# A change to a kernel

A Trainium2 kernel in raw Bass. Each change is traced through the code before it is run; then its result is given, and at the end why.

## The inputs

From the reference program:

~~~python
D_MODEL = 1024
BATCH = 1
SEQ = 128
DEPTH = 2
DEC_BATCH = 1
DEC_SEQ = 256
PAST_LEN = 128
GRID_W = 64
EPS = 1e-6
N_EVEN = (DEPTH + 1) // 2
N_ODD = DEPTH // 2
ML_HEADS = 4
ML_DK = 128
ML_DV = 128
ML_CHUNK = 64
MLA_HEADS = 8
MLA_Q_RANK = 384
MLA_KV_RANK = 256
MLA_NOPE = 64
MLA_ROPE = 32
MLA_V = 64
ATTN_BLOCK = 128
ROPE_BASE = 10000.0
SSD_HEADS = 8
SSD_P = 64
SSD_GROUPS = 2
SSD_N = 128
SSD_CHUNK = 64
GDN_HEADS = 4
GDN_DK = 128
GDN_DV = 128
GDN_CHUNK = 64
CONV_W = 5
MOE_GROUPS = 4
MOE_PER_GROUP = 8
MOE_EXPERTS = MOE_GROUPS * MOE_PER_GROUP
MOE_TOPK = 2
MOE_FF = 256
ML_W = ML_HEADS * ML_DK
MLA_OUT = MLA_HEADS * MLA_V
EVEN_SPLIT = [ML_W, ML_W, ML_HEADS * ML_DV, ML_HEADS * ML_DV, 2 * ML_HEADS, 2 * ML_HEADS,
              MLA_Q_RANK, MLA_KV_RANK, MLA_ROPE]
IN_EVEN = sum(EVEN_SPLIT)
OUT_EVEN = ML_HEADS * ML_DV + MLA_OUT
SSD_W = SSD_HEADS * SSD_P
SSD_BC = SSD_GROUPS * SSD_N
SSD_CONV_CH = SSD_W + 2 * SSD_BC
GDN_W = GDN_HEADS * GDN_DK
~~~

The reference program's inputs, by name, type and shape:

~~~text
x_prompt: float32 [1, 128, 1024]
x_sample: float32 [1, 256, 1024]
c: float32 [1, 1024]
cache_mla_kv: float32 [1, 1, 128, 256]
cache_mla_krope: float32 [1, 1, 128, 32]
state_mlstm_C: float32 [1, 1, 2, 4, 128, 128]
state_mlstm_n: float32 [1, 1, 2, 4, 128]
state_mlstm_m: float32 [1, 1, 2, 4]
state_ssd: float32 [1, 1, 2, 8, 64, 128]
state_gdn: float32 [1, 1, 2, 4, 128, 128]
c_ctx: float32 [1024]
ada_w: float32 [2, 1024, 6144]
ada_b: float32 [2, 6144]
norm_mix: float32 [2, 1024]
norm_ffn: float32 [2, 1024]
w_in_even: float32 [1, 1024, 2736]
ml_i_bias: float32 [1, 2, 4]
ml_f_bias: float32 [1, 2, 4]
ml_norm: float32 [1, 4, 128]
mla_q_norm: float32 [1, 384]
mla_w_uq: float32 [1, 384, 768]
mla_kv_norm: float32 [1, 256]
mla_w_ukv: float32 [1, 256, 1024]
w_out_even: float32 [1, 1024, 1024]
w_in_odd: float32 [1, 1024, 3616]
ssd_conv_w: float32 [1, 5, 1024]
ssd_conv_b: float32 [1, 1024]
ssd_dt_bias: float32 [1, 2, 8]
ssd_A_log: float32 [1, 2, 8]
ssd_D: float32 [1, 8]
ssd_norm: float32 [1, 512]
gdn_conv_w: float32 [1, 5, 1536]
gdn_conv_b: float32 [1, 1536]
gdn_dt_bias: float32 [1, 2, 4]
gdn_A_log: float32 [1, 2, 4]
gdn_norm: float32 [1, 128]
w_out_odd: float32 [1, 1024, 1024]
moe_w_group: float32 [2, 1024, 4]
moe_b_group: float32 [2, 4]
moe_w_expert: float32 [2, 1024, 32]
moe_b_expert: float32 [2, 32]
moe_w_gate: float32 [2, 32, 1024, 256]
moe_w_up: float32 [2, 32, 1024, 256]
moe_w_down: float32 [2, 32, 256, 1024]
norm_final: float32 [1024]
~~~

## The kernel

This version passes the check below. Parts that the changes do not touch are left out, as marked.

~~~python
from contextlib import ExitStack
import numpy as np
import concourse.bass as bass
from concourse import mybir
F32 = mybir.dt.float32
I32 = mybir.dt.int32
U32 = mybir.dt.uint32
ALU = mybir.AluOpType
ACT = mybir.ActivationFunctionType
AX = mybir.AxisListType.X
P = 128
D = 1024
KD = D // P
PROMPT, SAMPLE = 128, 256
T = PROMPT + SAMPLE
TILES = T // P
SEGS = ((0, 0, PROMPT), (1, PROMPT, T))
EPS = 1e-6
NEG = -1e30
ML_H, DK = 4, 128
Q_RANK, KV_RANK, NOPE, ROPE, V_DIM, MLA_H = 384, 256, 64, 32, 64, 8
QK_DIM = NOPE + ROPE
# ... lines 23 to 38 left out
GROUPS, EXPERTS, FF = 4, 32, 256
ROUTES = GROUPS + EXPERTS
# ... lines 41 to 45 left out
C_ID, C_ONE, C_UP, C_LO, C_NUP, C_NLO = (i * P for i in range(6))
# ... lines 47 to 53 left out
def const_table():
    c = np.zeros((P, C_ALL), np.float32)
    row, col = np.arange(P)[:, None], np.arange(P)[None, :]
# ... lines 57 to 179 left out
def build(nc, a, o):
    jobs = plan_jobs()
    job_at = {j: n for n, j in enumerate(jobs)}
# ... lines 183 to 187 left out
    with es:
        sems = {}
        def S(name):
            if name not in sems:
                sems[name] = es.enter_context(nc.semaphore(name))
            return sems[name]
# ... lines 194 to 196 left out
        y_dram = nc.dram_tensor("y_rows", (2 * T, D), F32).ap()
# ... lines 198 to 201 left out
        def bank(*job):
            return psum[:, job_at[job] % BANKS, :]
        def computed(*job):
            n = job_at[job]
            return full[n % BANKS], n // BANKS + 1
# ... lines 207 to 214 stand in the diff
            return ap.rearrange("p (h n) -> p h n", h=h)
        cst = sb("cst", [P, C_ALL])
        ident, ones = cst[:, C_ID:C_ID + P], cst[:, C_ONE:C_ONE + P]
# ... lines 218 to 225 left out
        xT = sb("xT", [P, KD, T])
        hT = sb("hT", [P, KD, T])
        mix = sb("mix", [P, KD, T])
        rB = sb("rB", [P, T])
        ring = sb("ring", [P, RING, SLOT])
        cc = sb("cc", [P, 2, KD])
        sil = sb("sil", [P, KD, 32])
        mod_rows = sb("mod_rows", [P, 512])
        adab = sb("adab", [P, 2, 6, KD])
        gains = sb("gains", [P, 5, KD])
        modT = sb("modT", [P, 2, 6, KD, 2])
        amp = sb("amp", [P, 2, 2, KD, 2])
        rows = sb("rows", [P, P])
        colsT = sb("colsT", [P, P])
        wr = sb("wr", [P, 2, KD, ROUTES])
        br = sb("br", [P, 2, ROUTES])
        route = sb("route", [P, 12, TILES, ROUTES])
        comb = sb("comb", [P, TILES, EXPERTS])
        slots_f = sb("slots_f", [P, 6, 2, TILES])
# ... lines 245 to 255 left out
        alog = sb("alog", [P, 2, 12])
        dskip = sb("dskip", [P, SSD_H])
        mprev0 = sb("mprev0", [P, 8])
        eps = sb("eps", [P, 1])
# ... lines 260 to 263 left out
        arena = sb("arena", [P, room])
        used = [0, 0]
        def carve(n, at=None):
            if at is None:
                at = used[0]
                used[0] += n
            assert at + n <= room, (at, n, room)
            used[1] = max(used[1], at + n)
            return arena[:, at:at + n]
        gu = [carve(2 * KD * FF).rearrange("p (w k f) -> p w k f", w=2, k=KD) for _ in range(2)]
        dn = [carve(2 * D).rearrange("p (j d) -> p j d", j=2) for _ in range(2)]
        base = used[0]
        sg = carve(2 * T).rearrange("p (j t) -> p j t", j=2)
        actT = [carve(2 * T).rearrange("p (j t) -> p j t", j=2) for _ in range(2)]
        used[0] = base
        hrow = [carve(D) for _ in range(2)]
        hg = [carve(KD * CAP).rearrange("p (k s) -> p k s", k=KD) for _ in range(2)]
# ... lines 281 to 287 stand in the diff
        tail = carve(TILES * TAIL).rearrange("p (c n) -> p c n", c=TILES)
# ... lines 289 to 291 left out
        kvpast = carve(KV_RANK)
        base = used[0]
        x_rows = arena[:, base:base + TILES * D].rearrange("p (c d) -> p c d", c=TILES)
# ... lines 295 to 303 left out
        used[0] = base
# ... lines 305 to 316 left out
        used[0] = 0
# ... lines 318 to 321 left out
        spin, sp, lg, cb, tot, ecb, etot, edif, ncb = (
            carve(72).rearrange("p (d c h) -> p d c h", d=2, c=TILES) for _ in range(9))
        beta, edb = (carve(24).rearrange("p (d c h) -> p d c h", d=2, c=TILES) for _ in range(2))
        wA = carve(24)
        base = used[0]
        cin = carve(CONV_TILES * CIN).rearrange("p (i t) -> p i t", i=CONV_TILES)
        used[0] = base
        l2 = carve(8 * COUT).rearrange("p (i t) -> p i t", i=8)
        used[0] = base
# ... lines 331 to 348 left out
        lf = sm(24, 24).rearrange("p (d c h) -> p d c h", d=2, c=TILES)
        tf = sm(48, 24).rearrange("p (d c h) -> p d c h", d=2, c=TILES)
# ... lines 351 to 357 left out
        ms12 = sm(200, 12)
        ms3 = sm(212, 3)
        ms6 = sm(216, 3)
# ... lines 361 to 366 left out
        def every(eng):
            count = {}
            def done(ins, name):
                count[name] = count.get(name, 0) + 1
                ins.then_inc(S(name), 1)
                eng.wait_ge(S(name), count[name])
            def take(ins, *job):
                sem, n = taken(*job)
# ... lines 375 to 381 left out
        def _(sp):
            sp.dma_start(cst[:], a["consts"]).then_inc(S("x_in"), 16)
            for c in range(TILES):
                src = a["x_prompt"][0] if c == 0 else a["x_sample"][0, (c - 1) * P:c * P, :]
                sp.dma_start(x_rows[:, c, :], src).then_inc(S("x_in"), 16)
            with nc.allow_non_contiguous_dma(reason="small vectors"):
                sp.dma_start(cc[:, 0, :], a["c_ctx"].rearrange("(p k) -> p k", k=KD)).then_inc(S("cond_in"), 16)
                sp.dma_start(cc[:, 1, :], a["c"][0].rearrange("(p k) -> p k", k=KD)).then_inc(S("cond_in"), 16)
            ring_full = [S(f"ring{n}_full") for n in range(RING)]
            def load(n):
                kind, what, _ = weights[n]
                slot = ring[:, n % RING, :]
                if (kind, what) == ("out", (1, 0)):
                    sp.wait_ge(S("odd_ms"), 1)
                if n >= RING:
                    sp.wait_ge(*computed(*weights[n - RING][2]))
# ... lines 398 to 411 left out
                else:
# ... lines 413 to 417 left out
                    else:
                        sp.dma_start(dst[:, :, 0:16], w[:, :, DT:DT + 16]).then_inc(ring_full[n % RING], 16)
                        src, dst = w[:, :, GA:GA + 16], dst[:, :, 16:32]
                sp.dma_start(dst, src).then_inc(ring_full[n % RING], 16)
            def h_rows_out(l):
                for c in range(TILES):
                    for half in range(2):
                        sp.wait_ge(*taken("hr", l, c, half))
                    sp.dma_start(h_dram[c * P:(c + 1) * P, :], hrows[:, c, :]).then_inc(S("h_rows_out"), 16)
            def experts(l, dense):
                wg, wu, wd = (a[n][l] for n in ("moe_w_gate", "moe_w_up", "moe_w_down"))
                kind = f"{'dense' if dense else 'gathered'}{l}_"
                per_gu, per_y = (2, 6) if dense else (2, 2)
                def load_expert(e, u):
                    for w, m in ((0, wg), (1, wu)):
                        sp.dma_start(gu[u][:, w], m[bass.ds(e, 1)].rearrange("e (p k) f -> p (e k) f", k=KD))\
                          .then_inc(S(f"{kind}gu{u}_in"), 16)
                    return lambda: sp.dma_start(dn[u], wd[bass.ds(e, 1)].rearrange("e (p j) d -> p (e j) d", j=2))\
# ... lines 436 to 441 stand in the diff
                        sp.wait_ge(S(f"{kind}gu_computed"), e * per_gu - per_gu)
                        down = load_expert(e, u)
                        sp.wait_ge(S(f"{kind}y_computed"), e * per_y - per_y)
                        down()
            def moe(l):
                sp.wait_ge(*x_ready(2 * l + 1))
                if l == 0:
# ... lines 449 to 458 stand in the diff
                load(n)
# ... lines 460 to 464 left out
        def _(pool):
# ... lines 466 to 471 left out
            with nc.allow_non_contiguous_dma(reason="small vectors"):
                for l in range(2):
                    pool.dma_start(adab[:, l], a["ada_b"][l].rearrange("(i p k) -> p i k", i=6, k=KD)).then_inc(S("bias_in"), 16)
                for n, v in enumerate((a["norm_mix"][0], a["norm_mix"][1], a["norm_ffn"][0], a["norm_ffn"][1], a["norm_final"])):
                    pool.dma_start(gains[:, n, :], v.rearrange("(p k) -> p k", k=KD)).then_inc(S("gains_in"), 16)
# ... lines 477 to 510 left out
                pool.wait_ge(S("zeroed"), 1)
# ... lines 512 to 515 left out
                def gathered(l):
# ... lines 517 to 532 left out
                    pool.wait_ge(S("h_rows_out"), 16 * TILES * (l + 1))
                    pool.wait_ge(S("rows_clear"), l + 1)
                    def gather(e, u):
                        nc.gpsimd.tensor_copy(index[0:CAP, u, :], table[0:CAP, bass.ds(e, 1), :].rearrange("p e w -> p (e w)"))\
                            .then_inc(S(f"gathered{l}_index"), 1)
                        carry(e, 0, (S(f"gathered{l}_index"), e + 1))
                        pool.indirect_dma_start(
                            out=hrow[u][0:CAP, :], out_offset=None, in_=h_dram,
                            in_offset=bass.IndirectOffsetOnAxis(ap=index[0:CAP, u, 0:1].bitcast(U32), axis=0),
                            bounds_check=last_token, oob_is_err=False).then_inc(S(f"gathered{l}_hrow{u}_in"), 16)
                    def scatter(e, u):
                        carry(e, 1, (S(f"gathered{l}_sindex"), e + 1), (S(f"gathered{l}_ya"), e + 1),
                              (S(f"gathered{l}_yb"), e + 1))
                        pool.indirect_dma_start(
                            out=y_dram, out_offset=bass.IndirectOffsetOnAxis(ap=sindex[u][0:CAP, :].bitcast(U32), axis=0),
                            in_=yrow[u][0:CAP, :], in_offset=None, bounds_check=last_choice,
                            oob_is_err=False).then_inc(S(f"gathered{l}_yrow{u}_out"), 16)
                    def scatter_index(e, u):
                        nc.gpsimd.tensor_copy(sindex[u][0:CAP, :], table[0:CAP, bass.ds(e, 1), 1:2].rearrange("p e w -> p (e w)"))\
                            .then_inc(S(f"gathered{l}_sindex"), 1)
                    for u in range(2):
                        gather(u, u)
                    for u in range(2):
                        pool.wait_ge(S(f"gathered{l}_turned"), u + 1)
# ... lines 557 to 559 left out
                    with pool.Fori(1, EXPERTS // 2 - 1) as i:
                        for u in range(2):
                            e = i * 2 + u
                            pool.wait_ge(S(f"gathered{l}_turned"), e + 1)
                            gather(e + 2, u)
                            pool.wait_ge(S(f"gathered{l}_yrow{u}_out"), i * 16)
                            scatter_index(e, u)
                            scatter(e, u)
                    for u in range(2):
                        e = EXPERTS - 2 + u
                        pool.wait_ge(S(f"gathered{l}_yrow{u}_out"), 16 * (EXPERTS // 2 - 1))
                        scatter_index(e, u)
# ... lines 572 to 578 stand in the diff
                    pool.wait_ge(*taken("NU", u))
# ... lines 580 to 588 left out
                pool.wait_ge(*x_ready(2))
# ... lines 590 to 598 left out
                for d in range(2):
# ... lines 600 to 602 left out
                    pool.wait_ge(*taken("hT", d))
# ... lines 604 to 606 left out
                for c in range(TILES):
                    pool.wait_ge(S("y_rows"), 2 * (c + 1))
                    dst = o["yp"][0] if c == 0 else o["ys"][0, (c - 1) * P:c * P, :]
                    pool.dma_start(dst, mix[:].rearrange("p k t -> p (k t)")[:, c * D:(c + 1) * D]).then_inc(S("out"), 16)
# ... lines 611 to 616 left out
        def _(pe):
            at = [0]
            mm = nc.tensor.matmul
            def issue(*job):
                assert jobs[at[0]] == job, (jobs[at[0]], job)
                n = at[0]
                at[0] += 1
# ... lines 624 to 631 stand in the diff
            def weight(kind, what):
# ... lines 633 to 636 left out
                pe.wait_ge(S(f"ring{n % RING}_full"), ring_count[n % RING])
# ... lines 638 to 645 stand in the diff
                return slice(c * P, (c + 1) * P)
            pe.wait_ge(S("x_in"), 16 * (TILES + 1))
            for k in range(KD):
                b = issue("xt", k)
                for c in range(TILES):
                    ins = nc.tensor.transpose(b[:, tok(c)], x_rows[:, c, k::KD], ident)
# ... lines 652 to 669 left out
            def beside(*job):
                for one in parts_at.get(job, []):
                    modulate(*one)
            pe.wait_ge(S("silu_c"), 1)
            for l, i in MOD_PARTS[:MODS_FIRST]:
# ... lines 675 to 690 stand in the diff
                width = 512 if n < 5 else IN_EVEN - 5 * 512
                for c in range(TILES):
                    b = issue(name, c)
                    ready(contract(b[:, 0:width], lambda k: hT[:, k, tok(c)], lambda k: w[:, k, 0:width], KD))
# ... lines 695 to 794 left out
            for c in range(TILES):
# ... lines 796 to 802 left out
                for h in range(MLA_H):
# ... lines 804 to 812 left out
                    if h % 2:
                        b = issue("pv", c, h // 2)
                        for g in range(2):
                            hh = h - 1 + g
                            pe.wait_ge(*taken("pT", c, hh))
                            for t, kt in enumerate(tiles):
                                ins = mm(b[64 * g:64 * g + 64, 0:P], vv[:, kt, hh * 64:hh * 64 + 64],
                                         prT[:, (n - 1 + g) % 2, tok(t)], start=(t == 0), stop=(t == len(tiles) - 1))
                        ready(ins)
            def project_out(l):
                w = [weight("out", (l, half)).rearrange("p (k n) -> p k n", k=4) for half in range(2)]
                for m in range(KD):
# ... lines 825 to 835 stand in the diff
                pe.wait_ge(S("chosen"), l + 1)
                for c in range(TILES):
                    for k in range(c + 1):
                        ins = mm(b[:, c * EXPERTS:(c + 1) * EXPERTS], cum01[0] if k == c else ones, comb[:, k, :],
# ... lines 840 to 853 left out
            def gathered(l):
                clear_banks()
                kind = f"gathered{l}_"
                def turn(e, u, i):
                    pe.wait_ge(S(f"{kind}hrow{u}_in"), i * 16 + 16)
# ... lines 859 to 864 left out
                def expert(e, u, i, more):
                    pe.wait_ge(S(f"{kind}hg"), e + 1)
                    pe.wait_ge(S(f"{kind}gu{u}_in"), i * 32 + 32)
# ... lines 868 to 875 left out
                    pe.wait_ge(S(f"{kind}dn{u}_in"), i * 16 + 16)
                    for half in range(2):
                        ins = contract(psum[0:CAP, 4 + 2 * u + half, :], lambda j: act_s[u][:, j, :],
# ... lines 879 to 881 left out
                with pe.Fori(0, EXPERTS // 2 - 1) as i:
                    for u in range(2):
# ... lines 884 to 889 stand in the diff
                    for u in range(2):
                        e = i * 2 + u
                        pe.wait_ge(S(f"{kind}gu{u}_in"), i * 32 + 32)
# ... lines 893 to 898 left out
                        pe.wait_ge(S(f"{kind}dn{u}_in"), i * 16 + 16)
# ... lines 900 to 907 left out
            def moe(l):
# ... lines 909 to 911 left out
# ... lines 912 to 923 stand in the diff
            project_out(0)
# ... lines 925 to 935 stand in the diff
                b = issue("xb", i)
                ready(contract(b[:, 0:T], lambda k: w[:, k, tok(i % 4)], lambda k: hT[:, k, :], KD))
            w = wview(weight("odd", 6))
            for c in range(TILES):
                b = issue("zg", c)
                ready(contract(b, lambda k: hT[:, k, tok(c)], lambda k: w[:, k, :], KD))
# ... lines 942 to 1056 left out
            for f in range(8):
# ... lines 1058 to 1060 left out
                for c in range(TILES):
                    ins = nc.tensor.transpose(b[:, tok(c)], src[:, c, tok(f % 4)], ident)
# ... lines 1063 to 1065 left out
            project_out(1)
# ... lines 1067 to 1073 stand in the diff
                    for k in range(4):
                        ins = nc.tensor.transpose(b[:, tok(k)], hT[:, 4 * half + k, tok(c)], ident)
                    ready(ins)
            assert at[0] == len(jobs)
        @block.scalar
        def _(act):
# ... lines 1080 to 1086 stand in the diff
                act.wait_ge(*computed("mod_rows", l, i))
# ... lines 1088 to 1090 left out
            def beside(*job):
                for name, l, i in parts_at.get(job, []):
                    if name == "mod_rows":
                        mod_row_copy(l, i)
# ... lines 1095 to 1105 stand in the diff
                take(fn(qT[:, h, :], bank("qT", h)[:, 0:T], ACT.Copy, scale=DK ** -0.5), "qT", h)
            for h in range(4):
                act.wait_ge(*computed("kT", h))
                take(fn(kT[:, h, :], bank("kT", h)[:, 0:T], ACT.Copy), "kT", h)
# ... lines 1110 to 1118 stand in the diff
                for h in range(4):
                    ins = fn(ET[:, h * P:(h + 1) * P], mrt[:, h * P:(h + 1) * P], ACT.Exp, bias=rr[:, d, c, h:h + 1])
                ins.then_inc(S("et"), 1)
                act.wait_ge(S("ml_small"), u + 1)
                fn(aexp, mx, ACT.Exp)
                fn(emq, emq, ACT.Exp)
                fn(dec, dec, ACT.Exp)
# ... lines 1126 to 1139 stand in the diff
            for k in range(2):
# ... lines 1141 to 1152 left out
            scale = QK_DIM ** -0.5
            for c in range(TILES):
                nk = P if c == 0 else 3 * P
                def exponentials(h):
# ... lines 1157 to 1161 left out
                    take(fn(pr[:, n % 2, 0:nk], bank("sc", c, h)[:, 0:nk], ACT.Exp, scale=scale,
                            bias=nb[:, n % 2:n % 2 + 1], accum_out=rs[:, n % 2:n % 2 + 1]), "sc", c, h)
                exponentials(0)
                for h in range(MLA_H):
# ... lines 1166 to 1171 left out
                    if h % 2:
                        act.wait_ge(*computed("pv", c, h // 2))
# ... lines 1174 to 1183 stand in the diff
                        act.wait_ge(*computed("hr", l, c, half))
# ... lines 1185 to 1187 left out
            def gathered(l):
                kind = f"gathered{l}_"
# ... lines 1190 to 1193 left out
                def expert(e, u, i, more, first):
# ... lines 1195 to 1202 left out
                    fn(yrow[u][0:CAP, 0:512], psum[0:CAP, 4 + 2 * u, :], ACT.Copy).then_inc(S(f"{kind}ya"), 1)
# ... lines 1204 to 1211 left out
            def dense(l):
                with act.Fori(0, EXPERTS // 2) as i:
                    for u in range(2):
                        e = i * 2 + u
                        for j in range(2):
                            act.wait_ge(S(f"dense{l}_gu_computed"), e * 2 + (j + 1))
                            fn(sg[:, j, :], psum[:, 2 * j, 0:T], ACT.Silu).then_inc(S(f"dense{l}_silu"), 1)
# ... lines 1219 to 1244 left out
            done(fn(l2, conv[:, 8:16, :], ACT.Square), "l2_squares")
# ... lines 1246 to 1263 stand in the diff
                             bias=ncb[:, d, c, first_head + h:first_head + h + 1])
                ins.then_inc(S(name), 1)
            for pair in range(3):
# ... lines 1267 to 1284 left out
                if pair == 0:
                    for d in range(2):
                        act.wait_ge(*computed("hT", d))
# ... lines 1288 to 1294 stand in the diff
            norm(3)
# ... lines 1296 to 1304 left out
        def _(dve):
            done, take = every(dve)
            v = nc.vector
            tt, ts, stt = v.tensor_tensor, v.tensor_scalar, v.scalar_tensor_tensor
# ... lines 1309 to 1316 stand in the diff
            o_(v.memset(kpin[:, 0:NOPE], 0.0))
            for k in range(KD):
                dve.wait_ge(*computed("xt", k))
                take(v.tensor_copy(xT[:, k, :], bank("xt", k)[:, 0:T]), "xt", k)
# ... lines 1321 to 1334 left out
                modulation(l, i)
# ... lines 1336 to 1351 stand in the diff
            for name, dst in (("kN", kN), ("vN", vN)):
# ... lines 1353 to 1364 left out
            done(v.tensor_copy(mln[:, 1].rearrange("p d h -> p (d h)"), colsT[:, 120:128]), "n_start")
# ... lines 1366 to 1374 stand in the diff
            o_(v.tensor_copy(mst[:, 1].rearrange("p d h -> p (d h)"), mprev0[:]))
            o_(v.memset(mst[:, 0], 0.0))
            done(tt(rr, li, bcum, ALU.subtract), "r")
            for u, (d, c) in enumerate(units):
                s = int(c > 0)
                m = mst[:, s, d]
                dve.wait_ge(*computed("R", u))
                if u:
                    dve.wait_ge(S("ml_exps"), u)
                o_(v.tensor_reduce(mxa, heads(bank("R", u), 4), AX, ALU.max))
# ... lines 1385 to 1438 left out
            h12 = hsum.rearrange("p c (h n) -> p (c h) n", h=4)
# ... lines 1440 to 1446 stand in the diff
            dve.wait_ge(*taken("oN", 2))
# ... lines 1448 to 1451 left out
            cq, ck = tail[:, :, CQ0:CQ0 + Q_RANK], tail[:, :, CKV0:CKV0 + KV_RANK]
            sq3 = sqt.rearrange("p (c n) -> p c n", c=TILES)
            o_(tt(sq3, cq, cq, ALU.mult))
# ... lines 1455 to 1461 stand in the diff
            done(tt(ckn, ckn, bc(gkv, 1, [P, TILES, KV_RANK]), ALU.mult), "kv_norm")
# ... lines 1463 to 1482 left out
            scale = QK_DIM ** -0.5
# ... lines 1484 to 1507 left out
            def router(l):
                R = [route[:, n] for n in range(12)]
                sh = [P, TILES, GROUPS]
                def col(n, k=0):
                    return R[10][:, :, n:n + 1] if k == 0 else R[10][:, :, n:n + 1].to_broadcast([P, TILES, k])
# ... lines 1513 to 1517 left out
                def first_max(dst, top, src, n, sc):
                    rk = rank[:, EXPERTS - n:EXPERTS]
                    o_(v.tensor_reduce(col(top), src, AX, ALU.max))
                    o_(tt(dst, src, col(top, n), ALU.is_equal))
                    o_(tt(dst, dst, bc(rk, 1, [P, TILES, n]), ALU.mult))
                    o_(v.tensor_reduce(col(sc), dst, AX, ALU.max))
# ... lines 1524 to 1530 stand in the diff
                def by_group(x):
                    return x.rearrange("p c (g e) -> p c g e", g=GROUPS)
                full4 = [P, TILES, GROUPS, EXPERTS // GROUPS]
                o_(tt(by_group(em), by_group(el), bc(gs, 3, full4), ALU.mult))
                o_(tt(by_group(em), by_group(em), bc(pen, 3, full4), ALU.add))
                o1, o2 = R[5][:, :, 0:EXPERTS], R[6][:, :, 0:EXPERTS]
# ... lines 1537 to 1543 stand in the diff
                prod = R[7][:, :, 0:EXPERTS]
# ... lines 1545 to 1552 left out
                o_(ts(inc, bank("rk", l)[:, 0:TILES * EXPERTS].rearrange("p (c e) -> p c e", c=TILES), CAP + 0.5, None, ALU.is_gt))
                take(v.tensor_reduce(slots_f[:, 5, 0, 0:1], bank("rk", l)[:, TILES * EXPERTS:(TILES + 1) * EXPERTS], AX, ALU.max), "rk", l)
                done(ts(flag[0:1, l:l + 1], slots_f[0:1, 5, 0, 0:1], CAP + 0.5, None, ALU.is_gt), "flag")
                o_(ts(keep, rk, CAP + 0.5, None, ALU.is_le))
                o_(stt(slot, ex, -float(CAP), rk, ALU.mult, ALU.add))
                o_(ts(slot, slot, float(EXPERTS * CAP - 1 - OOB), None, ALU.add))
# ... lines 1559 to 1567 stand in the diff
                o_(tt(col(8), col(7), col(2), ALU.mult))
                for w in range(2):
                    o_(tt(wt[:, w, :], col(7 + w).rearrange("p c n -> p (c n)"), keep[:, w, :], ALU.mult))
                o_(tt(o1, o1, col(7, EXPERTS), ALU.mult))
                o_(tt(o2, o2, col(8, EXPERTS), ALU.mult))
                o_(tt(comb[:], o1, o2, ALU.add))
                o_(tt(comb[:], comb[:], inc, ALU.mult))
            def gathered(l):
                kind = f"gathered{l}_"
                def expert(e, u, i, first):
# ... lines 1578 to 1583 left out
                    v.tensor_copy(yrow[u][0:CAP, 512:D], psum[0:CAP, 5 + 2 * u, :]).then_inc(S(f"{kind}yb"), 1)
                for u in range(2):
                    expert(u, u, 0, True)
# ... lines 1587 to 1599 stand in the diff
                    for u in range(2):
                        e = i * 2 + u
                        for j in range(2):
                            dve.wait_ge(S(f"{kind}silu"), e * 2 + (j + 1))
                            tt(actT[u][:, j, :], sg[:, j, :], psum[:, 2 * j + 1, 0:T], ALU.mult)\
                                .then_inc(S(f"{kind}act"), 1)
                        for q in range(6):
                            c, half = q // 2, slice(q % 2 * 512, q % 2 * 512 + 512)
                            dve.wait_ge(S(f"{kind}y_computed"), e * 6 + (q + 1))
# ... lines 1609 to 1614 stand in the diff
                else:
                    dve.wait_ge(S("odd_out"), 64)
# ... lines 1617 to 1622 stand in the diff
            residual("o", 0, 2)
            norm(1)
            moe(0)
            residual("yt", 0, 5)
# ... lines 1627 to 1649 left out
            dve.wait_ge(*taken("dg"))
# ... lines 1651 to 1661 stand in the diff
                o_(ins) if d == 0 else done(ins, "log_decay")
            dve.wait_ge(*computed("cum", 1))
            o_(v.tensor_copy(cb.rearrange("p d c h -> p (d c h)"), bank("cum", 1)[:, 0:72]))
# ... lines 1665 to 1672 stand in the diff
                take(v.tensor_copy(hsT[:, 1, d, :], bank("h0T", d)), "h0T", d)
# ... lines 1674 to 1777 left out
            for c in range(TILES):
# ... lines 1779 to 1781 left out
                o_(tt(skip, ysum[:, c, :], ysum[:, c, :], ALU.mult))
# ... lines 1783 to 1789 stand in the diff
            done(tt(ysum, ysum, bc(gssd, 1, [P, TILES, 512]), ALU.mult), "odd_rows")
            og12 = ogsum.rearrange("p c (h n) -> p (c h) n", h=4)
            o_(tt(og12, og12, bc(ms12, 2, [P, 12, P]), ALU.mult))
# ... lines 1793 to 1828 left out
~~~

## The check

Each version is built for the chip and then run in the instruction-level simulator with its race detector on. The run must end, and the outputs must be finite and agree with the reference within bounds. A version can fail by a data race, a semaphore race, a deadlock, NaN or inf, wrong values, a read of memory that it has not written, or a refusal by the build. The simulator fills memory that was never written with NaN and refuses most reads of bytes that still belong to an earlier tile.

## Change 1, to the kernel above

~~~diff
--- before.py
+++ after.py
@@ -207,8 +207,8 @@
         def taken(*job):
             n = job_at[job]
             return free[n % BANKS], n // BANKS + 1
-        def x_ready(n):
-            return taken(*(("xt", KD - 1), ("o", 0, KD - 1), ("yt", 0, KD - 1), ("o", 1, KD - 1), ("yt", 1, KD - 1))[n])
+        def x_ready(n, k=KD - 1):
+            return taken(*(("xt", k), ("o", 0, k), ("yt", 0, k), ("o", 1, k), ("yt", 1, k))[n])
         def bc(ap, axis, shape):
             return ap.unsqueeze(axis).to_broadcast(shape)
         def heads(ap, h):
@@ -281,7 +281,9 @@
         sgs = carve(2 * CAP).rearrange("p (j s) -> p j s", j=2)
         act_s = [carve(2 * CAP).rearrange("p (j s) -> p j s", j=2) for _ in range(2)]
         yrow = [carve(D) for _ in range(2)]
-        ysel = arena[:, 0:TILES * 2 * D].rearrange("p (c w d) -> p c w d", c=TILES, w=2)
+        used[0] = base + 3 * 2 * T
+        ysel = carve(TILES * 2 * D).rearrange("p (c w d) -> p c w d", c=TILES, w=2)
+        diag = carve(TILES * 2 * P).rearrange("p (c w t) -> p c w t", c=TILES, w=2)
         hrows = mix[:].rearrange("p k t -> p (k t)").rearrange("p (c n) -> p c n", c=TILES)
         yacc = mix[:].rearrange("p k t -> p (k t)").rearrange("p (c d) -> p c d", c=TILES)
         used[0] = 0
@@ -436,6 +438,8 @@
                         .then_inc(S(f"{kind}dn{u}_in"), 16)
                 for u in range(2):
                     load_expert(u, u)()
+                if not dense:
+                    h_rows_out(l)
                 with sp.Fori(1, EXPERTS // 2) as i:
                     for u in range(2):
                         e = i * 2 + u
@@ -449,10 +453,10 @@
                     sp.wait_ge(S("even_out"), 32)
                 else:
                     sp.wait_ge(S("odd_out"), 64)
-                h_rows_out(l)
                 experts(l, dense=False)
                 with overflow(sp, l):
-                    sp.wait_ge(S("y_combined"), TILES * (l + 1))
+                    sp.wait_ge(S(f"gathered{l}_gu_computed"), 2 * EXPERTS)
+                    sp.wait_ge(S(f"gathered{l}_y_computed"), 2 * EXPERTS)
                     experts(l, dense=True)
             n_even = weight_at[("odd", 0)]
             for n in range(n_even):
@@ -572,7 +576,9 @@
                         scatter(e, u)
                     for u in range(2):
                         pool.wait_ge(S(f"gathered{l}_yrow{u}_out"), 16 * EXPERTS // 2)
-                    pool.dma_start(ysel, y_dram.rearrange("(c p w) d -> p c w d", c=TILES, w=2)).then_inc(S("chosen_in"), 16)
+                    for c in range(TILES):
+                        pool.dma_start(ysel[:, c], y_dram.rearrange("(c p w) d -> c p w d", c=TILES, w=2)[c])\
+                            .then_inc(S(f"chosen{c}_in"), 16)
                 pool.wait_ge(*taken("tb", 0))
                 pool.dma_start(o["krope"][0, 0], tail[:, 0, KPE0:KPE0 + ROPE]).then_inc(S("even_out"), 16)
                 for u in range(2):
@@ -624,8 +630,8 @@
                 if n >= BANKS:
                     pe.wait_ge(free[n % BANKS], n // BANKS)
                 return psum[:, n % BANKS, :]
-            def ready(ins):
-                n = at[0] - 1
+            def ready(ins, *job):
+                n = job_at[job] if job else at[0] - 1
                 ins.then_inc(full[n % BANKS], 1)
             ring_count = [0] * RING
             ring_at = [0]
@@ -638,8 +644,10 @@
                 return ring[:, n % RING, :]
             def wview(slot):
                 return slot.rearrange("p (k n) -> p k n", k=KD)
-            def contract(out, lhs, rhs, n):
+            def contract(out, lhs, rhs, n, first_of=None):
                 for k in range(n):
+                    if first_of is not None:
+                        pe.wait_ge(S("h"), KD * first_of + k + 1)
                     ins = mm(out, lhs(k), rhs(k), start=(k == 0), stop=(k == n - 1))
                 return ins
             def tok(c):
@@ -675,16 +683,18 @@
                 modulate("mod_rows", l, i)
                 modulate("mod", l, i)
             def norm(n):
-                pe.wait_ge(S("squares"), n + 1)
                 b = issue("ss", n)
-                ready(contract(b[:, 0:T], lambda k: ones, lambda k: mix[:, k, :], KD))
+                for k in range(KD):
+                    pe.wait_ge(S("squares"), KD * n + k + 1)
+                    ins = mm(b[:, 0:T], ones, hT[:, k, :], start=(k == 0), stop=(k == KD - 1))
+                ready(ins)
             norm(0)
-            pe.wait_ge(S("h"), 1)
             for n, name in ((0, "qT"), (1, "kT")):
                 w = wview(weight("even", n))
                 for h in range(4):
                     b = issue(name, h)
-                    ready(contract(b[:, 0:T], lambda k: w[:, k, h * P:(h + 1) * P], lambda k: hT[:, k, :], KD))
+                    ready(contract(b[:, 0:T], lambda k: w[:, k, h * P:(h + 1) * P], lambda k: hT[:, k, :], KD,
+                                   first_of=0 if (n, h) == (0, 0) else None))
             for n, name in ((1, "kN"), (2, "vN"), (3, "oN"), (4, "ta"), (5, "tb")):
                 if n > 1:
                     w = wview(weight("even", n))
@@ -825,11 +835,10 @@
                     b = issue("o", l, m)
                     ready(contract(b[:, 0:T], lambda k: w[k // 4][:, k % 4, m::KD], lambda k: mix[:, k, :], KD))
             def router(l):
-                pe.wait_ge(S("h"), 2 * l + 2)
                 b = issue("rt", l)
                 for c in range(TILES):
                     ins = contract(b[:, c * ROUTES:(c + 1) * ROUTES], lambda k: hT[:, k, tok(c)],
-                                   lambda k: wr[:, l, k, :], KD)
+                                   lambda k: wr[:, l, k, :], KD, first_of=2 * l + 1 if c == 0 else None)
                 ready(ins)
             def ranks(l):
                 b = issue("rk", l)
@@ -884,6 +893,8 @@
                         expert(i * 2 + u, u, i, True)
                 for u in range(2):
                     expert(EXPERTS - 2 + u, u, EXPERTS // 2 - 1, u == 0)
+                pe.wait_ge(S(f"{kind}ya"), EXPERTS)
+                pe.wait_ge(S(f"{kind}yb"), EXPERTS)
             def dense(l):
                 kind = f"dense{l}_"
                 with pe.Fori(0, EXPERTS // 2) as i:
@@ -912,12 +923,16 @@
                 gathered(l)
                 with overflow(pe, l):
                     dense(l)
-                pe.wait_ge(S("y_combined"), TILES * (l + 1))
-                for m in range(KD):
-                    b = issue("yt", l, m)
-                    for c in range(TILES):
-                        ins = nc.tensor.transpose(b[:, tok(c)], yacc[:, c, m::KD], ident)
-                    ready(ins)
+                    pe.wait_ge(S(f"dense{l}_merged"), 2 * TILES)
+                pe.wait_ge(S("diag"), l + 1)
+                banks = [issue("yt", l, m) for m in range(KD)]
+                for c in range(TILES):
+                    pe.wait_ge(S(f"chosen{c}_in"), 16 * (l + 1))
+                    for m in range(KD):
+                        for w in range(2):
+                            ins = mm(banks[m][:, tok(c)], ysel[:, c, w, m::KD], diag[:, c, w, :], start=(w == 0), stop=(w == 1))
+                        if c == TILES - 1:
+                            ready(ins, "yt", l, m)
             for m in range(4):
                 pe.wait_ge(*taken("hmT", m))
                 pe.wait_ge(*taken("pv", 2, m))
@@ -925,11 +940,10 @@
             norm(1)
             moe(0)
             norm(2)
-            pe.wait_ge(S("h"), 3)
             w = wview(weight("odd", 0))
             for c in range(TILES):
                 b = issue("zs", c)
-                ready(contract(b, lambda k: hT[:, k, tok(c)], lambda k: w[:, k, :], KD))
+                ready(contract(b, lambda k: hT[:, k, tok(c)], lambda k: w[:, k, :], KD, first_of=2 if c == 0 else None))
             for i in range(CONV_TILES):
                 if i % 4 == 0:
                     w = wview(weight("odd", 1 + i // 4))
@@ -1067,7 +1081,7 @@
             norm(3)
             moe(1)
             norm(4)
-            pe.wait_ge(S("h"), 5)
+            pe.wait_ge(S("h_final"), KD)
             for c in range(TILES):
                 for half in range(2):
                     b = issue("fin", c, half)
@@ -1080,7 +1094,7 @@
             done, take = every(act)
             fn = nc.scalar.activation
             act.wait_ge(S("cond_in"), 32)
-            act.wait_ge(S("sil_zero"), 1)
+            act.wait_ge(S("zeroed"), 1)
             done(fn(sil[:, :, 0:2], cc[:].rearrange("p j k -> p k j"), ACT.Silu), "silu_c")
             def mod_row_copy(l, i):
                 n = MOD_PARTS.index((l, i))
@@ -1095,11 +1109,19 @@
             for l, i in MOD_PARTS[:MODS_FIRST]:
                 mod_row_copy(l, i)
             def norm(n):
-                act.wait_ge(*x_ready(n))
-                done(fn(mix[:], xT[:], ACT.Square), "squares")
+                for k in range(KD):
+                    act.wait_ge(*x_ready(n, k))
+                    fn(hT[:, k, :], xT[:, k, :], ACT.Square).then_inc(S("squares"), 1)
                 act.wait_ge(*computed("ss", n))
                 take(fn(rB[:], bank("ss", n)[:, 0:T], ACT.Sqrt, scale=1.0 / D, bias=eps[:, 0:1]), "ss", n)
-            act.wait_ge(S("eps"), 1)
+                if n == 4:
+                    return
+                l, w = n // 2, n % 2
+                for k in range(KD):
+                    act.wait_ge(S("scaled"), KD * n + k + 1)
+                    for j, t0, t1 in SEGS:
+                        ins = fn(hT[:, k, t0:t1], hT[:, k, t0:t1], ACT.Identity, bias=modT[:, l, 3 * w, k, j:j + 1])
+                    ins.then_inc(S("h"), 1)
             norm(0)
             for h in range(4):
                 act.wait_ge(*computed("qT", h))
@@ -1110,9 +1132,9 @@
             for c in range(TILES):
                 act.wait_ge(*computed("oN", c))
                 take(fn(oS[:, c, :], bank("oN", c), ACT.Sigmoid), "oN", c)
-            act.wait_ge(S("f_abs"), 1)
+            act.wait_ge(S("log_inputs"), 1)
             done(fn(tf, tf, ACT.Exp, scale=-1.0), "act_own")
-            done(fn(tf, tf, ACT.Ln, bias=1.0), "f_ln")
+            done(fn(tf, tf, ACT.Ln, bias=1.0), "logarithms")
             for u, (d, c) in enumerate(units):
                 beside("MR", u)
                 act.wait_ge(*taken("MR", u))
@@ -1126,14 +1148,14 @@
                 fn(wk, wk, ACT.Exp).then_inc(S("ml_exps"), 1)
             beside("hmT", 0)
             act.wait_ge(S("hm_ms"), TILES)
-            done(fn(ms12, ms12, ACT.Sqrt, scale=1.0 / DK, bias=eps[:, 0:1]), "hm_rt")
+            done(fn(ms12, ms12, ACT.Sqrt, scale=1.0 / DK, bias=eps[:, 0:1]), "roots")
             for h in range(4):
                 act.wait_ge(*computed("hmT", h))
                 take(fn(mix[:, h, :], bank("hmT", h)[:, 0:T], ACT.Copy), "hmT", h)
             beside("cqT", 0)
             act.wait_ge(S("mla_ms"), 1)
             fn(ms3, ms3, ACT.Sqrt, scale=1.0 / Q_RANK, bias=eps[:, 0:1])
-            done(fn(ms6, ms6, ACT.Sqrt, scale=1.0 / KV_RANK, bias=eps[:, 0:1]), "mla_rt")
+            done(fn(ms6, ms6, ACT.Sqrt, scale=1.0 / KV_RANK, bias=eps[:, 0:1]), "roots")
             for k in range(3):
                 act.wait_ge(*computed("cqT", k))
                 take(fn(cqT[:, k, :], bank("cqT", k)[:, 0:T], ACT.Copy), "cqT", k)
@@ -1174,10 +1196,10 @@
                         take(fn(mix[:, 4 + h // 2, c * P:(c + 1) * P], bank("pv", c, h // 2)[:, 0:P], ACT.Copy),
                              "pv", c, h // 2)
             def router(l):
-                act.wait_ge(S("g_shift"), l + 1)
-                done(fn(route[:, 3, :, 0:GROUPS], route[:, 3, :, 0:GROUPS], ACT.Exp), "g_exp")
-                act.wait_ge(S("top_gap"), l + 1)
-                done(fn(route[:, 10, :, 2:3], route[:, 10, :, 2:3], ACT.Exp), "top_exp")
+                act.wait_ge(S("route_shift"), 2 * l + 1)
+                done(fn(route[:, 3, :, 0:GROUPS], route[:, 3, :, 0:GROUPS], ACT.Exp), "route_exp")
+                act.wait_ge(S("route_shift"), 2 * l + 2)
+                done(fn(route[:, 10, :, 2:3], route[:, 10, :, 2:3], ACT.Exp), "route_exp")
             def rows_out(l):
                 for c in range(TILES):
                     for half in range(2):
@@ -1246,18 +1268,18 @@
             for i in range(8):
                 act.wait_ge(*computed("l2", i))
                 take(fn(l2[:, i, :], bank("l2", i)[:, 0:COUT], ACT.Sqrt, bias=eps[:, 0:1]), "l2", i)
-            act.wait_ge(S("sp_in"), 1)
+            act.wait_ge(S("log_inputs"), 2)
             done(fn(sp, sp, ACT.Exp, scale=-1.0), "act_own")
-            done(fn(sp, sp, ACT.Ln, bias=1.0), "sp_ln")
-            fn(wA, alog[:].rearrange("p d h -> p (d h)"), ACT.Exp).then_inc(S("wA"), 1)
+            done(fn(sp, sp, ACT.Ln, bias=1.0), "logarithms")
+            fn(wA, alog[:].rearrange("p d h -> p (d h)"), ACT.Exp).then_inc(S("odd_gate_exps"), 1)
             for d in range(2):
                 src = dg[:, :, 28 + 4 * d - 4:32 + 4 * d - 4]
                 ins = fn(beta[:, d], src, ACT.Sigmoid)
-            ins.then_inc(S("beta"), 1)
+            ins.then_inc(S("odd_gate_exps"), 1)
             act.wait_ge(S("odd_cum"), 1)
             fn(ecb, cb, ACT.Exp)
             fn(etot, tot, ACT.Exp)
-            fn(edif, edif, ACT.Exp).then_inc(S("odd_exps"), 1)
+            fn(edif, edif, ACT.Exp).then_inc(S("odd_gate_exps"), 1)
             def decays(tile_, u, d, c, first_head, name):
                 for h in range(4):
                     ins = fn(tile_[:, h * P:(h + 1) * P], tile_[:, h * P:(h + 1) * P], ACT.Exp,
@@ -1288,7 +1310,7 @@
                         take(fn(hsO[:, d, :], bank("hT", d), ACT.Copy), "hT", d)
             act.wait_ge(S("odd_ms"), TILES)
             fn(ms3, ms3, ACT.Sqrt, scale=1.0 / 512, bias=eps[:, 0:1])
-            done(fn(ms12, ms12, ACT.Sqrt, scale=1.0 / DK, bias=eps[:, 0:1]), "odd_rt")
+            done(fn(ms12, ms12, ACT.Sqrt, scale=1.0 / DK, bias=eps[:, 0:1]), "roots")
             for f in range(8):
                 act.wait_ge(*computed("mT", f))
                 take(fn(mix[:, f, :], bank("mT", f)[:, 0:T], ACT.Copy), "mT", f)
@@ -1309,8 +1331,8 @@
             own = "dve_own"
             def o_(ins):
                 done(ins, own)
-            done(v.memset(sil[:], 0.0), "sil_zero")
-            done(v.memset(eps[:], EPS), "eps")
+            o_(v.memset(sil[:], 0.0))
+            o_(v.memset(eps[:], EPS))
             o_(v.memset(unused[:], OOB))
             zero_row = route[:].rearrange("p a c n -> p (a c n)")[:, 0:D]
             done(v.memset(zero_row, 0.0), "zeroed")
@@ -1336,16 +1358,16 @@
             def norm(n):
                 dve.wait_ge(*taken("ss", n))
                 o_(v.reciprocal(rB[:], rB[:]))
-                o_(tt(hT[:], xT[:], bc(rB[:], 1, [P, KD, T]), ALU.mult))
-                if n == 4:
-                    done(tt(hT[:], hT[:], bc(gains[:, 4, :], 2, [P, KD, T]), ALU.mult), "h")
-                    return
                 l, w = n // 2, n % 2
-                for j, t0, t1 in SEGS:
-                    o_(tt(hT[:, :, t0:t1], hT[:, :, t0:t1], bc(amp[:, l, w, :, j], 2, [P, KD, t1 - t0]), ALU.mult))
-                for j, t0, t1 in SEGS:
-                    ins = tt(hT[:, :, t0:t1], hT[:, :, t0:t1], bc(modT[:, l, 3 * w, :, j], 2, [P, KD, t1 - t0]), ALU.add)
-                    o_(ins) if j == 0 else done(ins, "h")
+                for k in range(KD):
+                    if n == 4:
+                        stt(hT[:, k, :], xT[:, k, :], gains[:, 4, k:k + 1], rB[:], ALU.mult, ALU.mult)\
+                            .then_inc(S("h_final"), 1)
+                        continue
+                    for j, t0, t1 in SEGS:
+                        ins = stt(hT[:, k, t0:t1], xT[:, k, t0:t1], amp[:, l, w, k, j:j + 1], rB[:, t0:t1],
+                                  ALU.mult, ALU.mult)
+                    ins.then_inc(S("scaled"), 1)
             def b4(ap):
                 return bc(ap, 2, [P, 4, P])
             norm(0)
@@ -1366,9 +1388,9 @@
             for d in range(2):
                 o_(tt(li[:, d], tail[:, :, 4 * d:4 * d + 4], bc(bias_e[:, 4 * d:4 * d + 4], 1, [P, TILES, 4]), ALU.add))
                 o_(tt(lf[:, d], tail[:, :, 8 + 4 * d:12 + 4 * d], bc(bias_e[:, 8 + 4 * d:12 + 4 * d], 1, [P, TILES, 4]), ALU.add))
-            done(stt(tf, lf, -1.0, lf, ALU.mult, ALU.max), "f_abs")
+            done(stt(tf, lf, -1.0, lf, ALU.mult, ALU.max), "log_inputs")
             o_(ts(lf, lf, 0.0, None, ALU.min))
-            dve.wait_ge(S("f_ln"), 1)
+            dve.wait_ge(S("logarithms"), 1)
             done(tt(lf, lf, tf, ALU.subtract), "log_decay")
             dve.wait_ge(*computed("cum", 0))
             take(v.tensor_copy(sm(72, 48), bank("cum", 0)[:, 0:48]), "cum", 0)
@@ -1440,7 +1462,7 @@
             for c in range(TILES):
                 o_(tt(t512, hsum[:, c, :], hsum[:, c, :], ALU.mult))
                 done(v.tensor_reduce(ms12[:, 4 * c:4 * c + 4], heads(t512, 4), AX, ALU.add), "hm_ms")
-            dve.wait_ge(S("hm_rt"), 1)
+            dve.wait_ge(S("roots"), 1)
             o_(v.reciprocal(ms12, ms12))
             o_(tt(h12, h12, bc(ms12, 2, [P, 12, P]), ALU.mult))
             o_(tt(hsum, hsum, bc(gml, 1, [P, TILES, 512]), ALU.mult))
@@ -1455,7 +1477,7 @@
             o_(v.tensor_reduce(ms3, sq3, AX, ALU.add))
             o_(tt(ckn, ck, ck, ALU.mult))
             done(v.tensor_reduce(ms6, ckn, AX, ALU.add), "mla_ms")
-            dve.wait_ge(S("mla_rt"), 1)
+            dve.wait_ge(S("roots"), 2)
             o_(v.reciprocal(ms3, ms3))
             o_(v.reciprocal(ms6, ms6))
             o_(tt(ckn, ck, bc(ms6, 2, [P, TILES, KV_RANK]), ALU.mult))
@@ -1524,7 +1546,7 @@
                     o_(tt(dst, dst, col(sc, n), ALU.is_equal))
                 gs = R[1][:, :, 0:GROUPS]
                 first_max(gs, 0, g, GROUPS, 9)
-                done(tt(R[3][:, :, 0:GROUPS], g, col(0, GROUPS), ALU.subtract), "g_shift")
+                done(tt(R[3][:, :, 0:GROUPS], g, col(0, GROUPS), ALU.subtract), "route_shift")
                 pen = R[2][:, :, 0:GROUPS]
                 o_(ts(pen, gs, -NEG, NEG, ALU.mult, ALU.add))
                 em = R[4][:, :, 0:EXPERTS]
@@ -1537,7 +1559,7 @@
                 first_max(o1, 3, em, EXPERTS, 9)
                 o_(stt(em, o1, 2 * NEG, em, ALU.mult, ALU.add))
                 first_max(o2, 4, em, EXPERTS, 9)
-                done(tt(col(2), col(4), col(3), ALU.subtract), "top_gap")
+                done(tt(col(2), col(4), col(3), ALU.subtract), "route_shift")
                 done(tt(comb[:], o1, o2, ALU.add), "chosen")
                 oh = [o1, o2]
                 rk, ex, keep, slot, wt = (slots_f[:, n] for n in range(5))
@@ -1559,9 +1581,9 @@
                 o_(tt(slot, slot, keep, ALU.mult))
                 o_(ts(slot, slot, float(OOB), None, ALU.add))
                 done(v.tensor_copy(slots_i[:], slot), "slots")
-                dve.wait_ge(S("g_exp"), l + 1)
+                dve.wait_ge(S("route_exp"), 2 * l + 1)
                 o_(v.tensor_reduce(col(5), R[3][:, :, 0:GROUPS], AX, ALU.add))
-                dve.wait_ge(S("top_exp"), l + 1)
+                dve.wait_ge(S("route_exp"), 2 * l + 2)
                 o_(ts(col(6), col(2), 1.0, None, ALU.add))
                 o_(tt(col(6), col(6), col(5), ALU.mult))
                 o_(v.reciprocal(col(7), col(6)))
@@ -1587,13 +1609,10 @@
                 with dve.Fori(1, EXPERTS // 2) as i:
                     for u in range(2):
                         expert(i * 2 + u, u, i, False)
-                dve.wait_ge(S("chosen_in"), 16 * (l + 1))
-                wt = slots_f[:, 4]
-                for c in range(TILES):
-                    o_(ts(ysel[:, c, 0, :], ysel[:, c, 0, :], wt[:, 0, c:c + 1], None, ALU.mult))
-                    done(stt(yacc[:, c, :], ysel[:, c, 1, :], wt[:, 1, c:c + 1], ysel[:, c, 0, :], ALU.mult, ALU.add), "y_combined")
             def dense(l):
                 kind = f"dense{l}_"
+                dve.wait_ge(S("h_rows_out"), 16 * TILES * (l + 1))
+                o_(v.memset(mix[:], 0.0))
                 v.memset(ms3, 0.0).then_inc(S(f"{kind}act"), 2)
                 v.memset(ms6, 0.0).then_inc(S(f"{kind}y_taken"), 4)
                 with dve.Fori(0, EXPERTS // 2) as i:
@@ -1609,6 +1628,11 @@
                             stt(yacc[:, c, half], psum[:, 4 + (6 * u + q) % 4, :], comb[:, c, bass.ds(e, 1)],
                                 yacc[:, c, half], ALU.mult, ALU.add).then_inc(S(f"{kind}y_taken"), 1)
                         dve.wait_ge(S(f"{kind}y_taken"), e * 6 + 10)
+                for c in range(TILES):
+                    dve.wait_ge(S(f"chosen{c}_in"), 16 * (l + 1))
+                    done(stt(ysel[:, c, 0, :], ysel[:, c, 0, :], slots_f[:, 4, 0, c:c + 1], yacc[:, c, :],
+                             ALU.mult, ALU.add), f"{kind}merged")
+                    done(v.tensor_copy(diag[:, c, 0, :], ident), f"{kind}merged")
             def moe(l):
                 if l == 0:
                     dve.wait_ge(S("even_out"), 32)
@@ -1617,6 +1641,10 @@
                 o_(v.memset(hrow[0], 0.0))
                 done(v.memset(hrow[1], 0.0), "rows_clear")
                 router(l)
+                for c in range(TILES):
+                    for w in range(2):
+                        ins = ts(diag[:, c, w, :], ident, slots_f[:, 4, w, c:c + 1], None, ALU.mult)
+                ins.then_inc(S("diag"), 1)
                 gathered(l)
                 with overflow(dve, l):
                     dense(l)
@@ -1651,11 +1679,11 @@
             for d in range(2):
                 for lo, n, src in ((0, 8, dg[:, :, 8 * d:8 * d + 8]), (8, 4, dg[:, :, 16 + 4 * d:20 + 4 * d])):
                     o_(tt(spin[:, d, :, lo:lo + n], src, bc(bias_o[:, d, lo:lo + n], 1, [P, TILES, n]), ALU.add))
-            done(stt(sp, spin, -1.0, spin, ALU.mult, ALU.max), "sp_in")
+            done(stt(sp, spin, -1.0, spin, ALU.mult, ALU.max), "log_inputs")
             o_(ts(spin, spin, 0.0, None, ALU.max))
-            dve.wait_ge(S("sp_ln"), 1)
+            dve.wait_ge(S("logarithms"), 2)
             o_(tt(sp, sp, spin, ALU.add))
-            dve.wait_ge(S("wA"), 1)
+            dve.wait_ge(S("odd_gate_exps"), 1)
             o_(ts(wA, wA, -1.0, None, ALU.mult))
             for d in range(2):
                 ins = tt(lg[:, d], sp[:, d], bc(wA[:, 12 * d:12 * d + 12], 1, [P, TILES, 12]), ALU.mult)
@@ -1665,8 +1693,8 @@
             take(v.tensor_copy(tot.rearrange("p d c h -> p (d c h)"), bank("cum", 1)[:, 72:144]), "cum", 1)
             o_(tt(edif, tot, cb, ALU.subtract))
             done(ts(ncb, cb, -1.0, None, ALU.mult), "odd_cum")
-            dve.wait_ge(S("odd_exps"), 1)
-            dve.wait_ge(S("beta"), 1)
+            dve.wait_ge(S("odd_gate_exps"), 3)
+            dve.wait_ge(S("odd_gate_exps"), 2)
             done(tt(edb, edif[:, :, :, 8:12], beta, ALU.mult), "odd_gates")
             for d in range(2):
                 dve.wait_ge(*computed("h0T", d))
@@ -1783,7 +1811,7 @@
                 o_(v.tensor_reduce(ms3[:, c:c + 1], skip, AX, ALU.add))
                 o_(tt(scr, ogsum[:, c, :], ogsum[:, c, :], ALU.mult))
                 done(v.tensor_reduce(ms12[:, 4 * c:4 * c + 4], heads(scr, 4), AX, ALU.add), "odd_ms")
-            dve.wait_ge(S("odd_rt"), 1)
+            dve.wait_ge(S("roots"), 3)
             o_(v.reciprocal(ms3, ms3))
             o_(v.reciprocal(ms12, ms12))
             o_(tt(ysum, ysum, bc(ms3, 2, [P, TILES, 512]), ALU.mult))
~~~

### Trace

1. Hunks in order.
- `x_ready(n, k)` becomes per column block.
- `ysel` moves to `base + 3*2*T`, and `diag` is added behind it.
- SP: `h_rows_out` moves after the first expert loads. The dense loads wait for `gathered{l}_gu_computed` and `gathered{l}_y_computed` at 64.
- Pool: three DMAs into `ysel[:, c]` on `chosen{c}_in`.
- PE: `ready(ins, *job)`, and `contract(first_of=)` waiting on `h`. `norm` reads squares from `hT`. There are new waits on `ya`/`yb`, and `yt` becomes matmuls of `ysel` with `diag`. The final wait is `h_final`.
- ACT: squares go into `hT`, and the shift is an Identity. Renamed semaphores: `zeroed`, `log_inputs`, `logarithms`, `roots`, `route_shift`, `route_exp`, `odd_gate_exps`.
- DVE: `norm` uses `stt` per k, and the combine is removed from `gathered`. `dense` gains an `o_(v.memset(mix[:], 0.0))` and a merge, and `moe` writes `diag`.

2. Norm counters. `squares` reaches 8n+k+1, and PE waits for exactly `KD * n + k + 1`. `scaled` is incremented once per k for n=0..3 (1..32), and `h` follows it on ACT. PE waits `first_of` 0, then 2l+1 (1 and 3), then 2; for n=3 the values are 25..32. n=4 uses `h_final`, which reaches 8. The numbers agree.

3. Is `hT` overwritten while still read? For norm 1, ACT squares block k after `taken("o", 0, k)`. That take follows an `o` matmul, and PE's earlier reads of `hT` precede it; the Trainium skill's TensorE page says matmuls complete in program order. For norm 2, `yt` is behind the router, the `hr` transposes and the dense matmuls. DVE overwrites the squares only after `dve.wait_ge(*taken("ss", n))`, when PE's whole sum has finished. ACT's Identity waits for `scaled`, whose increment is on the later of two `stt`s on one FIFO engine. Closed.

4. Is `rB` safe across norms? ACT writes it in norm n+1 only after waiting for all eight `scaled` of norm n. The reciprocal is followed by its own wait. `amp[..., j:j + 1]` and `modT[..., j:j + 1]` are [P,1] operands, legal as a scalar and as a bias. The lines that write `modT` are left out; no finding rests on them.

5. Arena placement. `gu` takes 2 x 4096 and `dn` 2 x 2048, so base = 12288. `sg` and both `actT` take 3 x 768 = 2304, ending at 14592, exactly where `ysel` begins. `ysel` ends at 20736 and `diag` at 21504. `hrow`, `hg`, `sgs`, `act_s` and `yrow` end at 12288+2048+16·CAP+6·CAP+2048, which for CAP=128 is 19200, below `diag`. `ysel` overlaps `yrow` and `hg`, but Pool waits for both `yrow{u}_out` at 256 before its DMAs, and those follow every `hg` read. `room` is left out, so its bound cannot be formed.

6. SP's earlier expert loads. `gu` and `dn` are now filled before `taken("hr", ...)`. `x_ready(2l+1)` and `even_out`/`odd_out` still precede them: the last `o` bank has been taken, so PE and the producers of `mix` are past their arena reads. For the dense loads, 2·32 = 64 of each computed count means PE has finished with both `gu` and `dn`.

7. New `yt`. Eight banks are issued in job order m=0..7, each with its `free` wait. `dense` uses bank numbers up to 7, so eight banks exist. Per token block, w=0 starts and w=1 stops before the next start in that bank. The start clears bits, not data, so finished columns survive. The product `ysel.T @ diag` is the weighted transpose. Raw gathered banks are drained by `ya` and `yb` at 32; after `dense`, PE waits for `dense{l}_merged` at 6 = 2·3.

8. Merged semaphores. `route_shift` runs 1,2 then 3,4, incremented by DVE alone; `route_exp` likewise by ACT. `roots` is 1, 2, 3 at three ACT `done`s. `odd_gate_exps` is 1 (`wA`), 2 (`beta`), 3 (`edif`), in order on one engine. `zeroed` follows the `sil` and `eps` memsets. Each waiter names the right value.

9. Instructions within a conditional region. `dense(l)` on DVE is entered under `with overflow(dve, l):`, and the flag is whether the largest rank exceeds `CAP + 0.5`. The old `dense` touched only `dense{l}_...` semaphores, with literal increments and waits, so skipping it cost nothing outside. The new one has `o_(v.memset(mix[:], 0.0))`. `o_` is `done(ins, own)` with own = "dve_own", and `done` executes `count[name] = count.get(name, 0) + 1`, `ins.then_inc(S(name), 1)`, `eng.wait_ge(S(name), count[name])`. The count is a Python number, raised while building whether or not the branch runs.

10. Can that be compensated? With N own increments before `dense(0)`, the memset is numbered N+1. If the branch is skipped, the hardware value stays N. The next `o_` outside, `o_(v.reciprocal(rB[:], rB[:]))` of norm 2 at the latest, increments to N+1 and waits for N+2. Only DVE's own instructions raise `dve_own`, and DVE is blocked in that wait. `count` is a local of `every`, and no printed line corrects it. The body of `overflow` is left out, but its use around `dense` and the computed flag mark it as the fallback for an overfull expert.

11. Are the other `done`s there harmful? The merges use `dense{l}_merged`, waited on only within the branch by DVE and PE, so skipping them is harmless. The `mix` memset's data side is also fine: it waits for `h_rows_out` at 48·(l+1).

12. Which path runs? 384 tokens with 2 choices over 32 experts average 24 per expert. CAP is left out, but a gathered path with a capacity exists because the usual input fits. Passing would need both layers to overflow, or a hidden correction.

13. Weighing. The norm pipeline, `ysel`/`diag` and the semaphore merges close. The `dve_own` count disagrees with the hardware as soon as one `dense` is skipped. DVE then stops in norm 2, `scaled` for n=2 never comes, ACT and PE wait behind it, and the run ends in a hang. It is independent of timing. The forecast is a deadlock, with the unseen `overflow` body and the input's routing as the remaining doubt.

Verdict before the run: it deadlocks (chance of passing: 13 in 100).

### Result

The version deadlocked.

~~~text
DeadlockException: Deadlock detected!
simulate(): machine quiescent with 64 timeline(s) still parked — deadlock:
  core 0 I-247: parked on SemWait { wait: SyncWait { sync_type: semaphore, id: 107, ant_name: Some("bank7_full"), wait_mode: sem_ge_imm, wait_value: Some(28), wait_reg: None }, receive_overhead_ns: 0 }
  core 0 I-2704: parked on SemWait { wait: SyncWait { sync_type: semaphore, id: 190, ant_name: Some("h"), wait_mode: sem_ge_imm, wait_value: Some(17), wait_reg: None }, receive_overhead_ns: 29 }
  core 0 I-5611: parked on SemWait { wait: SyncWait { sync_type: semaphore, id: 223, ant_name: Some("scaled"), wait_mode: sem_ge_imm, wait_value: Some(17), wait_reg: None }, receive_overhead_ns: 8 }
[cut]
~~~

## Trying a fix

Steps 9 and 10 found it: the skipped memset's `dve_own` count stops DVE in norm 2, so ACT lacks `scaled` 17 and PE `h` 17. `bank7_full` 28 likely waits behind them. The message is cut before DVE. The memset needs a branch-only count; `dense{l}_merged` supplies one.

~~~diff
--- before.py
+++ after.py
@@ -924,5 +924,5 @@
                 with overflow(pe, l):
                     dense(l)
-                    pe.wait_ge(S(f"dense{l}_merged"), 2 * TILES)
+                    pe.wait_ge(S(f"dense{l}_merged"), 2 * TILES + 1)
                 pe.wait_ge(S("diag"), l + 1)
                 banks = [issue("yt", l, m) for m in range(KD)]
@@ -1613,5 +1613,5 @@
                 kind = f"dense{l}_"
                 dve.wait_ge(S("h_rows_out"), 16 * TILES * (l + 1))
-                o_(v.memset(mix[:], 0.0))
+                done(v.memset(mix[:], 0.0), f"{kind}merged")
                 v.memset(ms3, 0.0).then_inc(S(f"{kind}act"), 2)
                 v.memset(ms6, 0.0).then_inc(S(f"{kind}y_taken"), 4)
~~~

A skipped branch now leaves `dve_own` as built. In a taken branch the memset is count 1 and the six merges are 2 to 7, which PE awaits before `yt`; no semaphore is added. The waits behind norm 2 then release. The remaining risk is a fault further on, in the odd layer, norm 3 or norm 4, which the stop in norm 2 kept from being run; their printed counts agree. Chance of passing: 80 in 100.

The patched version passed the check.

The run confirms that the skipped memset's count was the fault; the patched version was not run on a chip. The patch cures it: the memset still waits for its own completion, and nothing of the change is given up. The run at least skipped the first `dense`, so the total of seven in a taken branch rests on the printed lines. That `bank7_full` waits behind norm 2 is a guess at left-out lines, marked as likely.

## Why change 1 failed

The rule comes from the code: `done` fixes its wait value while building, so a wait after a region that may be skipped must not count an increment made inside it, unless the skipped path makes up that increment. In the earlier kernel, the printed lines of `dense` used only semaphores named for the branch, with increments and wait values from constants and the loop index. A chip would hang too when the branch is skipped, since the wait can never be met (not run).

The trace in hindsight. The forecast was right. Step 9 decided it, by setting the build-time count beside the conditional region, and step 10 carried the arithmetic through to the wait that cannot be met. The result settles the doubts of steps 10 and 12: the first `dense` was skipped, and the unseen body of `overflow` makes no correction to the count. CAP and the routing stood on left-out lines or inputs. Steps 4 and 5 also left `modT`'s writers and `room` open; the pass of the patched version closes these for the simulator. No second fault was named, and none showed.

To carry over. When an instruction is added inside a region that may be skipped at run time, check whether its helper advances a build-time count of a semaphore that code outside the region also waits on.
